# A change to a kernel

A Trainium2 kernel in Tile. Each change is traced through the code before it is run; then its result is given, and at the end why.

## The inputs

From the reference program:

~~~python
D_MODEL = 1024
BATCH = 1
SEQ = 1024
DEPTH = 2
N_A_LAYERS = DEPTH // 2
N_B_LAYERS = DEPTH - N_A_LAYERS
SSM_WIDTH = D_MODEL
GROUP = 16
N_GROUPS = SSM_WIDTH // GROUP
STATE = 64
DT_MIN = 1e-3
DT_MAX = 1e-1
N_HEADS = 16
HEAD_DIM = D_MODEL // N_HEADS
ATTN_WIDTH = N_HEADS * HEAD_DIM
Q_BLOCK = 128
EPS = 1e-6
kernel_name = "yoco_s5_fox_adaln_hybrid"
_drawn_inputs = setup_inputs
def setup_inputs(seed: int = 0) -> dict:
    key = jax.random.key(seed)
    ks = iter(jax.random.split(key, 40))
    f32 = jnp.float32
    def nrm(shape, scale):
        return scale * jax.random.normal(next(ks), shape, f32)
    D, E, G, P, NA, NB = D_MODEL, SSM_WIDTH, N_GROUPS, STATE, N_A_LAYERS, N_B_LAYERS
    AW, H = ATTN_WIDTH, N_HEADS
    inp = {}
    inp['x'] = nrm((BATCH, SEQ, D), 1.0)
    inp['c'] = nrm((BATCH, D), 1.0)
    inp['a_norm_g'] = 1.0 + nrm((NA, D), 0.02)
    inp['a_mod_w'] = nrm((NA, D, 3 * D), 0.5 * D ** -0.5)
    inp['a_mod_b'] = nrm((NA, 3 * D), 0.02)
    inp['a_w_in'] = nrm((NA, D, 2 * E), D ** -0.5)
    inp['a_log_dt'] = jax.random.uniform(next(ks), (NA, G), f32, math.log(DT_MIN), math.log(DT_MAX))
    inp['a_A_re'] = -0.5 + nrm((NA, G, P), 0.01)
    inp['a_A_im'] = math.pi * jnp.broadcast_to(jnp.arange(P, dtype=f32), (NA, G, P)) + nrm((NA, G, P), 0.01)
    inp['a_B_re'] = nrm((NA, G, P, GROUP), (2 * GROUP) ** -0.5)
    inp['a_B_im'] = nrm((NA, G, P, GROUP), (2 * GROUP) ** -0.5)
    inp['a_C_re'] = nrm((NA, G, GROUP, P), 0.5)
    inp['a_C_im'] = nrm((NA, G, GROUP, P), 0.5)
    inp['a_D'] = nrm((NA, E), 1.0)
    inp['a_w_glu'] = nrm((NA, E, E), E ** -0.5)
    inp['a_b_glu'] = nrm((NA, E), 0.02)
    inp['a_w_out'] = nrm((NA, E, D), E ** -0.5)
    inp['kv_norm_g'] = 1.0 + nrm((D,), 0.02)
    inp['kv_mod_w'] = nrm((D, 2 * D), 0.5 * D ** -0.5)
    inp['kv_mod_b'] = nrm((2 * D,), 0.02)
    inp['kv_w'] = nrm((D, 2 * AW + H), D ** -0.5)
    inp['kv_f_bias'] = jax.random.uniform(next(ks), (H,), f32, 1.0, 4.0)
    inp['k_norm_g'] = 1.0 + nrm((HEAD_DIM,), 0.02)
    inp['b_norm_g'] = 1.0 + nrm((NB, D), 0.02)
    inp['b_mod_w'] = nrm((NB, D, 3 * D), 0.5 * D ** -0.5)
    inp['b_mod_b'] = nrm((NB, 3 * D), 0.02)
    inp['b_w_in'] = nrm((NB, D, 2 * AW), D ** -0.5)
    inp['q_norm_g'] = 1.0 + nrm((NB, HEAD_DIM), 0.02)
    inp['b_w_out'] = nrm((NB, AW, D), AW ** -0.5)
    return inp
def setup_inputs(seed=0):
    import zlib
    import numpy as np
    out = dict(_drawn_inputs(seed))
    spreads = {}
    factors = {'a_norm_g': 8.0,
     'a_mod_b': 7.971,
     'a_A_re': 8.0,
     'a_b_glu': 8.0,
     'kv_norm_g': 8.0,
     'kv_mod_b': 8.0,
     'k_norm_g': 8.0,
     'b_norm_g': 8.0,
     'b_mod_b': 7.332,
     'q_norm_g': 8.0}
    for name, (base, spread) in spreads.items():
        noise = np.random.default_rng([zlib.crc32(name.encode()), seed]).standard_normal(out[name].shape)
        drawn = base * np.exp(spread * noise) if base else spread * noise
        out[name] = jnp.asarray(drawn.astype(out[name].dtype))
    for name, factor in factors.items():
        out[name] = (out[name] * factor).astype(out[name].dtype)
    return out
~~~

## The kernel

This version passes the check below. Parts that the changes do not touch are left out, as marked.

~~~python
import itertools
import math
from contextlib import ExitStack
import numpy as np
import concourse.bass as bass
import concourse.tile as tile
from concourse import mybir
from concourse.bass_utils import run_bass_kernel_spmd
from concourse.masks import make_identity
F32 = mybir.dt.float32
F32R = mybir.dt.float32r
BF16 = mybir.dt.bfloat16
AF = mybir.ActivationFunctionType
ALU = mybir.AluOpType
PSUM = bass.MemoryType.PSUM
DRAM = bass.MemoryType.DRAM
P = 128
D = 1024
KT = D // P
L = 1024
NG = 64
GC = 16
NS = 64
TC = 8
NCH = L // TC
NH = 16
HD = 64
HL = L // 2
EPS = 1e-6
BIG = 1e30
MAGIC = 12582912.0
LOOK = 2
U_FIRST = 4
GLU_MOD = 5
F_ROWS, Z_END = 2, 2
Z_FIRST, Z_STEP = 8, 2
ORDER = ((0, 0), (0, 1), (0, 2), (0, 3), (1, 0), (1, 1), (1, 2), (1, 3))
OUT_SEQ = ((0, 0), (1, 0), (0, 1), (1, 1), (2, 0), (2, 1), (3, 0), (3, 1),
           (4, 0), (5, 0), (6, 0), (7, 0), (6, 1), (7, 1), (4, 1), (5, 1))
PI_LO = 3.1415925
def trunk(tc, a, out):
    nc = tc.nc
    V, S, G, T, Q = nc.vector, nc.scalar, nc.gpsimd, nc.tensor, nc.sync
    top = ExitStack()
    with top:
        cst = top.enter_context(tc.tile_pool(name="cst", bufs=1))
        wpool = top.enter_context(tc.tile_pool(name="wpool", bufs=2))
        apool = top.enter_context(tc.tile_pool(name="apool", bufs=1))
        dram = top.enter_context(tc.tile_pool(name="dram", bufs=1, space=DRAM))
        pj = top.enter_context(tc.tile_pool(name="pj", bufs=2, space=PSUM))
        modx = ExitStack()
        modp = modx.enter_context(tc.tile_pool(name="modp", bufs=2, side="right"))
        def ctile(shape, nm, dt=F32):
            return cst.tile(shape, dt, name=nm, tag=nm)
# ... lines 55 to 63 left out
        c_b = modp.tile([P, D], F32, name="c_b", tag="c_b", bufs=1)
        Q.dma_start(out=c_b, in_=a["c"].broadcast_to([P, D]))
        Q.dma_start(out=vecs, in_=a["vecs"])
        vec, at0 = {}, 0
        for nm, w in (("a_g", 8), ("kv_g", 8), ("b_g", 8), ("b_glu", 8), ("kg", 1), ("qg", 1), ("modb", 64)):
            vec[nm] = vecs[:, at0:at0 + w]
            at0 += w
        fb_t = ctile([NH, 1], "fb_t")
        def weight_strip(src, shape, l_eng=None, pool=None):
            raw = (pool or wpool).tile(shape, F32, name="w_raw", tag="w_raw", bufs=2 if pool else 1)
            Q.dma_start(out=raw, in_=src)
            hi = wpool.tile(shape, F32R, name="w_hi", tag="w_hi")
            lo = wpool.tile(shape, F32R, name="w_lo", tag="w_lo")
            split(raw, hi, lo, None, l_eng)
            return hi, lo
        def copy_on(eng, o, i):
            if eng is S:
                S.activation(o, i, AF.Copy)
            elif eng is G:
                G.tensor_scalar(out=o, in0=i, scalar1=1.0, scalar2=0.0, op0=ALU.mult, op1=ALU.add)
            else:
                V.tensor_copy(out=o, in_=i)
        def split(x, hi, lo, h_eng=None, l_eng=None):
            copy_on(h_eng or S, hi, x)
            (l_eng or V).tensor_tensor(out=lo, in0=x, in1=hi.bitcast(F32), op=ALU.subtract)
        def act_tiles(more=0):
            return [[[apool.tile([P, HL + more * i], F32R, name=f"a{p}{k}_{i}", tag=f"a{p}{k}_{i}") for i in range(2)]
                     for k in range(KT)] for p in "HL"]
        def project_part(ps, w, act, half, ks, k0=0, k1=KT - 1):
            for k in ks:
                for n, (wt, at) in enumerate(((0, 0), (0, 1), (1, 0))):
                    T.matmul(ps, w[wt][:, k, :], act[at][k][half], start=(k == k0 and n == 0), stop=(k == k1 and n == 2))
        def project(w, act, half, nm):
            ps = pj.tile([P, HL], F32, name="pj_" + nm, tag="pj")
            project_part(ps, w, act, half, range(KT))
            return ps
        def project_late(w, act, nm):
            ps = [pj.tile([P, HL], F32, name=f"pj_{nm}{i}", tag="pj") for i in range(2)]
            for ks in (range(KT - 1), range(KT - 1, KT)):
                for i in range(2):
                    project_part(ps[i], w, act, i, ks)
            return ps
        S.activation(c_b, c_b, AF.Silu)
        mod = ctile([P, 64], "mod")
        def gemv(mw, n):
            V.tensor_tensor_reduce(out=mw, in0=mw, in1=c_b, scale=1.0, scalar=0.0,
                                   op0=ALU.mult, op1=ALU.add, accum_out=mod[:, n:n + 1])
        def modulate(n0, n1):
            for n in range(n0, n1):
                mw = mwp.tile([P, D], F32, name="modw", tag="modw")
                Q.dma_start(out=mw, in_=a["modw"][n])
                gemv(mw, n)
        def mod_bias(lo, hi, nm):
            t = ctile([P, hi - lo], nm)
            V.tensor_tensor(out=t, in0=mod[:, lo:hi], in1=vec["modb"][:, lo:hi], op=ALU.add)
            return t
        def mod_scale(lo, hi, g, nm):
            t = mod_bias(lo, hi, nm)
            V.scalar_tensor_tensor(out=t, in0=t, scalar=1.0, in1=g, op0=ALU.add, op1=ALU.mult)
            V.tensor_scalar(out=t, in0=t, scalar1=-0.5, scalar2=None, op0=ALU.mult)
            return t
        def neg2_rsqrt(v, r, ps, o):
            S.activation(v, ps, AF.Identity, bias=eps_t)
            S.activation(r, v, AF.Ln)
            S.activation(r, r, AF.Exp, scale=-0.5)
            V.tensor_tensor(out=v, in0=v, in1=r, op=ALU.mult)
            V.tensor_tensor(out=v, in0=v, in1=r, op=ALU.mult)
            V.scalar_tensor_tensor(out=o, in0=v, scalar=-3.0, in1=r, op0=ALU.add, op1=ALU.mult)
        def modulated(x, k, i, s, sh, act, pool=None, l_eng=None):
            sl = slice(HL * i, HL * i + HL)
            h = pool.tile([P, HL], F32, name="hmod", tag="hmod", bufs=2) if pool else x[k][:, sl]
            S.activation(act[0][k][i], x[k][:, sl], AF.Identity, scale=s[:, k:k + 1], bias=sh[:, k:k + 1])
            V.tensor_scalar(out=h, in0=x[k][:, sl], scalar1=s[:, k:k + 1], scalar2=sh[:, k:k + 1], op0=ALU.mult, op1=ALU.add)
            (l_eng or V).tensor_tensor(out=act[1][k][i], in0=h, in1=act[0][k][i].bitcast(F32), op=ALU.subtract)
        z_d = dram.tile([D, 2, HL], F32, name="z_d", tag="z_d")
        u_d = dram.tile([D, TC, NCH], F32, name="u_d", tag="u_d")
        y_d = dram.tile([KT, P, 8 * NCH], F32, name="y_d", tag="y_d")
        def y_rows(e):
            return y_d[e].rearrange("(i c) (g k) -> (c g) i k", c=GC, k=NCH)
        l0 = ExitStack()
        with l0:
            s5 = l0.enter_context(tc.tile_pool(name="s5", bufs=1, reuse_waits="tile"))
            x0x = ExitStack()
            xp = x0x.enter_context(tc.tile_pool(name="xp", bufs=1, reuse_waits="tile"))
            pj0 = x0x.enter_context(tc.tile_pool(name="pj0", bufs=1, space=PSUM, reuse_waits="tile"))
            tmp = x0x.enter_context(tc.tile_pool(name="s5tmp", bufs=1, reuse_waits="tile"))
            are = tmp.tile([P, NG], F32, name="are")
            aim = tmp.tile([P, NG], F32, name="aim")
            ldt = tmp.tile([NG, 1], F32, name="ldt")
# ... lines 153 to 156 left out
            def tt(o, x, y, op, eng=V):
                eng.tensor_tensor(out=o, in0=x, in1=y, op=op)
            def mul(o, x, y, eng=V):
                tt(o, x, y, ALU.mult, eng)
            def halves(nm, top_v, bot_v):
                t = s5.tile([P, 1], F32, name=nm, tag=nm)
                G.memset(t[0:64], top_v)
                G.memset(t[64:128], bot_v)
                return t
# ... lines 166 to 171 left out
            ebase = tmp.tile([P, NG], F32, name="ebase")
            G.memset(ebase, e32)
            def exp_exact(o, y, t, base):
                G.tensor_tensor(out=o, in0=base, in1=y, op=ALU.pow)
                V.tensor_scalar(out=t, in0=y, scalar1=ecorr, scalar2=1.0, op0=ALU.mult, op1=ALU.add)
                mul(o, o, t)
            dt1 = tmp.tile([NG, 1], F32, name="dt1")
            dt1t = tmp.tile([NG, 1], F32, name="dt1t")
            exp_exact(dt1, ldt, dt1t, ebase[0:NG, 0:1])
            ddt = tmp.tile([NG, NG], F32, name="ddt")
            V.tensor_scalar(out=ddt, in0=ident[0:NG, 0:NG], scalar1=dt1, scalar2=None, op0=ALU.mult)
            onest = tmp.tile([NG, P], F32, name="onest")
            G.memset(onest, 1.0)
            dps = pj0.tile([P, NG], F32, name="dps", tag="dps")
            T.matmul(dps[:, 0:NG], onest, ddt, start=True, stop=True)
            dt = tmp.tile([P, NG], F32, name="dt")
            V.tensor_copy(out=dt, in_=dps[:, 0:NG])
            t0 = tmp.tile([P, NG], F32, name="t0")
            mag = tmp.tile([P, NG], F32, name="mag")
            adt = tmp.tile([P, NG], F32, name="adt")
            adt1 = tmp.tile([P, NG], F32, name="adt1")
            mul(adt, are, dt)
            exp_exact(mag, adt, adt1, ebase)
            q2 = q2x = modp.tile([P, L], F32, name="q2x", tag="q2x", bufs=1)
            biz = ctile([P, KT], "biz")
            act = act_tiles(2)
            w01 = [None] * 2
            s_a, sc1, ga = (ctile([P, 8], nm) for nm in ("s_a", "sc1", "ga"))
            V.tensor_scalar(out=sc1, in0=vec["modb"][:, 8:16], scalar1=1.0, scalar2=None, op0=ALU.add)
            V.tensor_scalar(out=ga, in0=vec["a_g"], scalar1=-0.5, scalar2=None, op0=ALU.mult)
            u01 = [[pj0.tile([P, HL], F32, name=f"u{e}_{c}", tag=f"u{e}_{c}") for c in range(2)] for e in range(2)]
            def mod_tile(n):
                mw = xp.tile([P, D], F32, name="mwx", tag="mwx", bufs=4)
                d = Q.dma_start(out=mw, in_=a["modw"][n])
                gemv(mw, n)
                return d
            CH = ((0, 0, 512), (1, 0, 256), (1, 256, 514))
            TOK = (0, 512, 768)
            def in_part(ps, w, c, ks):
                i, c0, c1 = CH[c]
                for k in ks:
                    for n, (wt, at) in enumerate(((0, 0), (0, 1), (1, 0))):
                        T.matmul(ps[:, 0:c1 - c0], w[wt][:, k, :], act[at][k][i][:, c0:c1],
                                 start=(k == 0 and n == 0), stop=(k == KT - 1 and n == 2))
            wu = pj.tile([P, HL], F32, name="wu", tag="pj")
            for _ in range(18):
                T.matmul(wu[:, 0:P], onesm, onesm, start=True, stop=True)
            mps = [pj.tile([P, HL], F32, name=f"msx{i}", tag="pj") for i in range(2)]
            for k in range(KT):
                mod_tile(8 + k)
                xt = xp.tile([P, L], F32, name="xt", tag="xt", bufs=4)
                Q.dma_start(out=xt, in_=a["xT"][:, k, :])
                if k < 2:
                    w01[k] = weight_strip(a["a_w_in"][k], [P, KT, P])
                V.scalar_tensor_tensor(out=s_a[:, k:k + 1], in0=mod[:, 8 + k:9 + k], scalar=sc1[:, k:k + 1], in1=ga[:, k:k + 1],
                                       op0=ALU.add, op1=ALU.mult)
                for i in range(2):
                    hi, xs = act[0][k][i][:, 0:HL], xt[:, HL * i:HL * i + HL]
                    S.activation(hi, xs, AF.Copy, scale=s_a[:, k:k + 1])
                    last_lo = V.scalar_tensor_tensor(out=act[1][k][i][:, 0:HL], in0=xs, scalar=s_a[:, k:k + 1], in1=hi.bitcast(F32),
                                                     op0=ALU.mult, op1=ALU.subtract).ins
                sq = xp.tile([P, L], F32, name="sqx", tag="sqx", bufs=3)
                sq_end = S.activation(sq, xt, AF.Square).ins
                for i in range(2):
                    T.matmul(mps[i], onesm, sq[:, HL * i:HL * i + HL], start=(k == 0), stop=(k == KT - 1))
            for k in range(KT):
                for e in range(2):
                    for c in range(2):
                        in_part(u01[e][c], w01[e], c, (k,))
            for k in range(KT):
                last_mod = mod_tile(k)
                hi, b = act[0][k][1][:, HL:], vec["modb"][:, k:k + 1]
                m = mod[:, k:k + 1].broadcast_to([P, 2])
                S.activation(hi, m, AF.Identity, bias=b)
                V.scalar_tensor_tensor(out=act[1][k][1][:, HL:], in0=m, scalar=b, in1=hi.bitcast(F32),
                                       op0=ALU.add, op1=ALU.subtract)
            with tc.issue_after(sq_end):
                S.preload_act_table_set("natural_log_exp_and_others")
            vx = xp.tile([P, L], F32, name="vx")
            for i in range(2):
                sl = slice(HL * i, HL * i + HL)
                neg2_rsqrt(vx[:, sl], q2[:, sl], mps[i], q2[:, sl])
            def in_chunks(w, nm, bi, done=None, order=(2, 0, 1)):
                for c in order:
                    if done and c < 2:
                        ps = done[c]
                    else:
                        ps = pj.tile([P, HL], F32, name=f"{nm}_{c}", tag="pj")
                        in_part(ps, w, c, range(KT))
                    n = 512 if c == 0 else 256
                    if c == 2:
                        V.tensor_copy(out=bi, in_=ps[:, n:n + 1])
                    yield TOK[c], n, ps
            def u_strip(e, w=None, done=None):
                w = w or weight_strip(a["a_w_in"][e], [P, KT, P])
                ut = s5.tile([P, TC, NCH], F32, name="ut", tag="ut")
                bi = s5.tile([P, 1], F32, name="bi", tag="bi", bufs=3)
                ets = []
                for t0_, n, ps in in_chunks(w, f"u{e}", bi, done, (0, 1, 2) if e == 2 else (2, 0, 1)):
                    et = s5.tile([P, HL], F32, name="et", tag="et", bufs=3)
                    V.tensor_tensor(out=et[:, 0:n], in0=ps[:, 0:n], in1=q2[:, t0_:t0_ + n], op=ALU.mult)
                    ets.append((t0_, n, et))
                    while ets and (e != 2 or t0_ == TOK[2]):
                        a0, m, x = ets.pop(0)
                        S.activation(ut[:, :, a0 // TC:(a0 + m) // TC].rearrange("p j k -> p k j"),
                                     x[:, 0:m].rearrange("p (k j) -> p k j", j=TC), AF.Identity, bias=bi)
                Q.dma_start(out=u_d[P * e:P * e + P], in_=ut)
            def z_strips(*es):
                for e in es:
                    w = weight_strip(a["a_w_in"][8 + e], [P, KT, P], l_eng=V)
                    ez = [s5.tile([P, TC, 64], F32, name=f"ez{i}", tag="et", bufs=3) for i in range(2)]
                    for t0_, n, ps in in_chunks(w, f"z{e}", biz[:, e:e + 1]):
                        i, k0 = t0_ // HL, t0_ % HL // TC
                        S.activation(ez[i][:, :, k0:k0 + n // TC].rearrange("p j k -> p k j"),
                                     ps[:, 0:n].rearrange("p (k j) -> p k j", j=TC), AF.Copy)
                        if k0 == 0:
                            Q.dma_start(out=z_d[P * e:P * e + P, i], in_=ez[i].rearrange("p j k -> p (j k)"))
            for e in range(U_FIRST):
                if e < 2:
                    u_strip(e, w01[e], u01[e])
                else:
                    u_strip(e)
            gate = ExitStack()
            gate.enter_context(tc.issue_after(last_lo))
            th = tmp.tile([P, 8, NG], F32, name="th")
            mul(th[:, 0], aim, dt)
            for i in range(1, 8):
                S.activation(th[:, i], th[:, 0], AF.Copy, scale=float(4 << i))
            ta, tb = (tmp.tile([P, 8, NG], F32, name=f"ang{i}") for i in range(2))
            V.tensor_scalar(out=ta, in0=th, scalar1=1.0 / (2 * math.pi), scalar2=MAGIC, op0=ALU.mult, op1=ALU.add)
            V.tensor_scalar(out=ta, in0=ta, scalar1=MAGIC, scalar2=None, op0=ALU.subtract)
            c1 = 6.28125
            c2 = float(np.float32(np.round((2 * math.pi - c1) * 2 ** 22) / 2 ** 22))
# ... lines 305 to 310 left out
            S.activation(sn, th[:, 0], AF.Sin)
            S.activation(cs, tb[:, 0], AF.Sin, scale=-1.0, bias=hpi)
            turn = ta
            S.activation(turn[:, 1:], th[:, 1:], AF.Copy, scale=1.0 / (2 * math.pi))
            turn = [turn[:, i + 1].unsqueeze(2) for i in range(7)]
            ylo = s5.tile([P, NG, 16], F32, name="ylo", tag="ylo")
            xhi = s5.tile([P, NG, 8], F32, name="xhi", tag="xhi")
# ... lines 318 to 324 left out
            def st(nm, w=NG):
                return s5.tile([P, w], F32, name=nm, tag=nm)
            pwr = s5.tile([P, NG, 9], F32, name="pwr")
            pwi = s5.tile([P, NG, 9], F32, name="pwi")
            mul(pwr[:, :, 1], mag, cs)
            mul(pwi[:, :, 1], mag, sn)
            def cmul(orr, oi, xr, xi, yr, yi, u, w, eng=V):
                mul(u, xr, yr, eng)
                mul(w, xi, yi, eng)
                tt(orr, u, w, ALU.subtract, eng)
                mul(u, xr, yi, eng)
                mul(w, xi, yr, eng)
                tt(oi, u, w, ALU.add, eng)
            pu = tmp.tile([P, NG, 8], F32, name="pu")
            pw = tmp.tile([P, NG, 8], F32, name="pw")
            minb = [s5.tile([P, 8, 8, GC], F32, name="minb0")]
# ... lines 341 to 347 left out
            rvr = s5.tile([P, NG, 7], F32, name="rvr")
            rvi = s5.tile([P, NG, 7], F32, name="rvi")
# ... lines 350 to 356 left out
            den = tmp.tile([P, NG], F32, name="den")
            cr = tmp.tile([P, NG], F32, name="cr")
            ci = tmp.tile([P, NG], F32, name="ci")
            nr = tmp.tile([P, NG], F32, name="nr")
# ... lines 361 to 363 left out
            V.reciprocal(out=den, in_=den)
            V.tensor_scalar(out=nr, in0=pwr[:, :, 1], scalar1=-1.0, scalar2=None, op0=ALU.add)
            mul(cr, nr, are)
            mul(t0, pwi[:, :, 1], aim)
# ... lines 368 to 370 left out
            mul(t0, nr, aim)
            tt(ci, ci, t0, ALU.subtract)
            mul(ci, ci, den)
            bb = s5.tile([P, NG, GC], F32, name="bb", tag="bb")
            bbs = s5.tile([P, NG, GC], F32, name="bbs", tag="bbs")
            x1m = s5.tile([P, NG, GC], F32, name="x1m", tag="x1m")
            x2m = s5.tile([P, NG, GC], F32, name="x2m", tag="x2m")
            with tc.issue_after(last_mod.ins):
                for o, i0, i1 in ((bb, "B_re", "B_im"), (bbs, "B_im", "B_re"), (x1m, "C_re", "C_im"), (x2m, "C_im", "C_re")):
                    Q.dma_start(out=o[0:64], in_=a[i0])
# ... lines 381 to 386 left out
            for gs in (slice(0, 32), slice(32, 64)):
# ... lines 388 to 392 left out
                mul(bbs[:, gs], bbs[:, gs], crb)
                tt(bbs[:, gs], bbs[:, gs], pb, ALU.subtract)
            dsk = s5.tile([GC, NG], F32, name="dsk")
            Q.dma_start(out=fb_t, in_=a["f_bias"])
            Q.dma_start(out=dsk, in_=a["D"])
            x0x.close()
            s5ps = l0.enter_context(tc.tile_pool(name="s5ps", bufs=1, space=PSUM, reuse_waits="tile"))
            sbm = l0.enter_context(tc.tile_pool(name="sbm", bufs=2, reuse_waits="tile"))
            sb = l0.enter_context(tc.tile_pool(name="sb", bufs=2, reuse_waits="tile"))
            minb.append(sbm.tile([P, 8, 8, GC], F32, name="minb1", tag="minb1", bufs=1))
            G.memset(minb[1], 0.0)
            def s5_tables(e):
                cT, sT = (sb.tile([P, 8, NCH], F32, name=nm, tag=nm) for nm in ("cT", "sT"))
                n8 = slice(8 * e, 8 * e + 8)
                sh = [P, 8, 8, 16]
                tt(sT.rearrange("p g (x y) -> p g x y", y=16), xhi[:, n8].unsqueeze(3).broadcast_to(sh),
                   ylo[:, n8].unsqueeze(2).broadcast_to(sh), ALU.add)
                V.tensor_scalar(out=cT, in0=sT, scalar1=MAGIC, scalar2=-MAGIC, op0=ALU.add, op1=ALU.add)
                tt(sT, sT, cT, ALU.subtract)
                S.activation(cT, sT, AF.Abs)
                S.activation(cT, cT, AF.Sin, scale=-2 * PI_LO, bias=hpi)
                S.activation(sT, sT, AF.Sin, scale=tpi)
                return cT, sT
            def s5_matrices(e):
                kev = sbm.tile([GC, 8, 8, GC], F32, name="kev", tag="kev", bufs=1)
                moa = sbm.tile([P, 8, 9, GC], F32, name="moa", tag="moa")
                min_ = sbm.tile([P, 8, P], F32, name="min_", tag="min_", bufs=1)
                ga_ = slice(8 * e, 8 * e + 8)
                dd = sbm.tile([GC, 8, GC], F32, name="dd", tag="dd")
                shd = [GC, 8, GC]
                mul(dd, dsk[:, ga_].unsqueeze(2).broadcast_to(shd), ident[0:GC, 0:GC].unsqueeze(1).broadcast_to(shd))
                for hb in range(2):
                    g0 = 8 * e + 4 * hb
                    gs = slice(g0, g0 + 4)
                    ls = slice(4 * hb, 4 * hb + 4)
                    wm = sbm.tile([P, 4, GC, TC], F32, name="wm", tag="wm", bufs=1)
                    tm = sbm.tile([P, 4, GC, TC], F32, name="tm", tag="tm", bufs=1)
# ... lines 430 to 436 left out
                    tm2 = sbm.tile([P, 4, 8, GC], F32, name="tm2", tag="tm", bufs=1)
# ... lines 438 to 441 left out
                    ps = s5ps.tile([P, 4, P], F32, name="pin", tag="pk", bufs=2)
# ... lines 443 to 445 left out
                    pk = s5ps.tile([P, 4, P], F32, name="pk", tag="pk", bufs=2)
# ... lines 447 to 455 left out
            def swap_halves(o, x, q=S):
                for hh in range(2):
                    q.dma_start(out=o[64 * hh:64 * hh + 64], in_=x[64 - 64 * hh:128 - 64 * hh])
            def s5_run(e, mats, tabs):
                moa, min_, mi = mats
                cT, sT = tabs
                uu = sb.tile([P, 8, NCH], F32, name="uu", tag="uu")
                loaded.append(Q.dma_start(out=uu, in_=u_d[P * e:P * e + P].rearrange("(g c) j k -> (c j) g k", c=GC)).ins)
                def big(nm, bufs=1):
                    return sb.tile([P, 8, NCH], F32, name=nm, tag=nm, bufs=bufs)
                v1, v2 = big("v1"), big("v2")
                for hb in range(2):
                    vp_ = s5ps.tile([P, 4, P], F32, name="vps", tag="vps", bufs=2)
# ... lines 469 to 484 left out
                mul(sT, sT, r3)
                tt(cT, cT, sT, ALU.subtract)
                yb = big("r1", 2)
                for hb in range(2):
                    py = s5ps.tile([P, 4, P], F32, name="py", tag="py", bufs=2)
# ... lines 490 to 495 left out
            mats, tabs, loaded = {}, {}, []
            for o in ("T0 T1 M0 U4 R0 M1 U5 R1 T2 T3 M2 U6 R2 M3 U7 Z0 R3 T4 T5 M4 Z1 R4 M5 Z2 R5 T6 T7 M6 Z3 R6 M7 Z4 R7 Z5 Z67").split():
                e = int(o[1])
                if o[0] == "U":
                    u_strip(e)
                elif o[0] == "Z":
                    z_strips(*map(int, o[1:]))
                elif o[0] == "T":
                    with tc.high_priority():
                        tabs[e] = s5_tables(e)
                elif o[0] == "M":
                    with tc.high_priority():
                        mats[e] = s5_matrices(e)
                else:
                    with tc.high_priority():
                        s5_run(e, mats.pop(e), tabs.pop(e))
            def part(t, i):
                return t[:, :, 64 * i:64 * i + 64]
            def jk(t):
                return t.rearrange("p (j k) -> p j k", j=TC)
            def kj(t):
                return t.rearrange("p (k j) -> p j k", j=TC)
            def split_part(y, k, i):
                S.activation(jk(act[0][k][i]), part(y, i), AF.Copy)
                V.tensor_tensor(out=jk(act[1][k][i]), in0=part(y, i), in1=jk(act[0][k][i].bitcast(F32)), op=ALU.subtract)
            act = act_tiles()
            yls = []
            for k in range(KT):
                pool, tag = ((s5, "bb"), (s5, "bbs"), (s5, "x1m"), (s5, "x2m"), (sbm, "kev"), (s5, "ut"), (sb, "uu"), (sb, "uu"))[k]
                yls.append(pool.tile([P, TC, NCH], F32, name=f"yl{k}", tag=tag, bufs=2 if tag == "uu" else 1))
                with tc.issue_after(loaded[-1]):
                    last_y = Q.dma_start(out=yls[k], in_=y_rows(k)).ins
            for i in range(2):
                for k in range(KT - 1):
                    split_part(yls[k], k, i)
            for i in range(2):
                split_part(yls[KT - 1], KT - 1, i)
            wg = [weight_strip(a["a_w_glu"][e], [P, KT, P], V) for e in range(2)]
            psg = project_late(wg[0], act, "g0_")
        x1_d = dram.tile([D, L], F32, name="x1_d", tag="x1_d")
        mwp = modx.enter_context(tc.tile_pool(name="mwp", bufs=2, side="right", reuse_waits="tile"))
        lx = ExitStack()
        xnp = lx.enter_context(tc.tile_pool(name="xnp", bufs=1, side="right", reuse_waits="tile"))
        x1 = [xnp.tile([P, L], F32, name=f"x1_{k}", tag=f"x1_{k}") for k in range(KT)]
        l0b = ExitStack()
        wvx = ExitStack()
        with l0b:
            ypx = ExitStack()
            yp = ypx.enter_context(tc.tile_pool(name="yp", bufs=1, reuse_waits="tile"))
            wk = l0b.enter_context(tc.tile_pool(name="wk", bufs=2, side="right", reuse_waits="tile"))
            yd = {}
            q2p = yp.tile([P, 2, TC, 64], F32, name="q2p")
            S.activation(q2p, q2x.rearrange("p (h k j) -> p h j k", h=2, j=TC), AF.Copy)
            yt = [yp.tile([P, TC, NCH], F32, name=f"yt{k}", tag=f"yt{k}") for k in range(KT)]
            for e, i in [(e, i) for e in range(KT - 2) for i in range(2)] + [(e, i) for i in range(2) for e in (KT - 2, KT - 1)]:
                if i == 0 and e >= 2:
                    wg.append(weight_strip(a["a_w_glu"][e], [P, KT, P], V, wk))
                sl = slice(HL * i, HL * i + HL)
                zt = wk.tile([P, HL], F32, name="zt2", tag="zt2")
                zs = wk.tile([P, HL], F32, name="zs", tag="zs")
                sg = wk.tile([P, HL], F32, name="sg", tag="sg")
                with tc.issue_after(last_y):
                    Q.dma_start(out=zt, in_=z_d[P * e:P * e + P, i])
                    if i == 0:
                        yd[e] = Q.dma_start(out=yt[e], in_=y_rows(e)).ins
                    elif e < GLU_MOD:
                        with tc.issue_after(yd[e]):
                            modulate(16 + 3 * e, 19 + 3 * e)
                V.tensor_tensor(out=jk(zt), in0=jk(zt), in1=q2p[:, i], op=ALU.mult)
                S.activation(zs, zt, AF.Sigmoid, bias=biz[:, e:e + 1])
                V.scalar_tensor_tensor(out=zs, in0=zt, scalar=biz[:, e:e + 1], in1=zs, op0=ALU.add, op1=ALU.mult)
                ps = project(wg[e], act, i, f"g{e}_{i}") if e else psg[i]
                S.activation(sg, ps, AF.Sigmoid, bias=vec["b_glu"][:, e:e + 1])
                V.tensor_tensor(out=zs, in0=sg, in1=zs, op=ALU.mult)
                V.tensor_tensor(out=part(yt[e], i), in0=part(yt[e], i), in1=jk(zs), op=ALU.mult)
            act = act_tiles()
            for i in range(2):
                for k in range(KT):
                    split_part(yt[k], k, i)
            ypx.close()
            wv = wvx.enter_context(tc.tile_pool(name="wv", bufs=2, reuse_waits="tile"))
            psa = top.enter_context(tc.tile_pool(name="psa", bufs=3, space=PSUM, side="right", reuse_waits="tile"))
            psb = top.enter_context(tc.tile_pool(name="psb", bufs=3, space=PSUM, side="right", reuse_waits="tile"))
            gate_a = mod_bias(16, 24, "gate_a")
            held, acc, seen = {}, [None] * 2, [0, 0]
            for e, i in OUT_SEQ:
                sl = slice(HL * i, HL * i + HL)
                if e not in held:
                    if len(held) == 2:
                        del held[min(held, key=lambda n: held[n][0])]
                    held[e] = (len(seen) + sum(seen), weight_strip(a["a_w_out"][e], [P, KT, P], V, wk))
                xr = wk.tile([P, HL], F32, name="xr", tag="zt2")
                xd = Q.dma_start(out=xr, in_=a["xT"][:, e, sl]).ins
                n = 16 + 3 * GLU_MOD + sum(seen) - 1
                if sum(seen) and n < 40:
                    with tc.issue_after(xd):
                        modulate(n, n + 1)
                ps = project(held[e][1], act, i, f"o{e}_{i}")
                V.scalar_tensor_tensor(out=kj(x1[e][:, sl]), in0=jk(ps), scalar=gate_a[:, e:e + 1], in1=kj(xr),
                                       op0=ALU.mult, op1=ALU.add)
                Q.dma_start(out=x1_d[P * e:P * e + P, sl], in_=x1[e][:, sl])
                sq = wk.tile([P, HL], F32, name="sq1", tag="sg" if seen[i] else "zs" if i else "acc", bufs=1 if seen[i] == 0 and i == 0 else 2)
                sq_end = S.activation(sq, x1[e][:, sl], AF.Square).ins
                if seen[i] == 0:
                    acc[i] = sq
                elif seen[i] < KT - 1:
                    G.tensor_tensor(out=acc[i], in0=acc[i], in1=sq, op=ALU.add)
                else:
                    if i == 0:
                        with tc.issue_after(sq_end):
                            S.preload_act_table_set("natural_log_exp_and_others")
                    mps = pj.tile([P, HL], F32, name=f"ms1_{i}", tag="pj")
                    T.matmul(mps, onesm, acc[i], start=True, stop=False)
                    T.matmul(mps, onesm, sq, start=False, stop=True)
                    v, r = wk.tile([P, HL], F32, name="rv1", tag="zs"), wk.tile([P, HL], F32, name="rr1", tag="sg")
                    neg2_rsqrt(v, r, mps, q2[:, sl])
                seen[i] += 1
        v_d = dram.tile([L, NH, 2 * HD], F32, name="v_d", tag="v_d")
        k_d = dram.tile([2, D, L], F32, name="k_d", tag="k_d")
        q_d = dram.tile([2, D, L], F32, name="q_d", tag="q_d")
        f_d = dram.tile([NH, L], F32, name="f_d", tag="f_d")
        l1a = ExitStack()
        with l1a:
            hp = l1a.enter_context(tc.tile_pool(name="hp", bufs=2, reuse_waits="tile"))
            nhalf = hp.tile([P, 4], F32, name="nhalf", tag="nhalf", bufs=1)
            G.memset(nhalf, -0.5)
            s_kv = mod_scale(32, 40, vec["kv_g"], "s_kv")
            sh_kv = mod_bias(24, 32, "sh_kv")
            act = act_tiles()
            for i in range(2):
                sl = slice(HL * i, HL * i + HL)
                for k in range(KT):
                    (G if k % 2 else V).tensor_tensor(out=x1[k][:, sl], in0=x1[k][:, sl], in1=q2[:, sl], op=ALU.mult)
                    modulated(x1, k, i, s_kv, sh_kv, act, xnp, G if k % 3 == 1 else V)
            wide_dma, last_kl, last_nt = [], [], []
            def wide(src, f_src=None):
                raw = wv.tile([P, KT, 256], F32, name="wvr", tag="wvr", bufs=1)
                wide_dma.append(Q.dma_start(out=raw, in_=src).ins)
                wh = wv.tile([P, KT, 256 + NH], F32R, name="wvh", tag="wvh")
                wl = wv.tile([P, KT, 256 + NH], F32R, name="wvl", tag="wvl")
                S.activation(wh[:, :, 0:256], raw, AF.Copy)
                V.tensor_tensor(out=wl[:, :, 0:256], in0=raw, in1=wh[:, :, 0:256].bitcast(F32), op=ALU.subtract)
                if f_src is not None:
                    rf = wv.tile([P, KT, NH], F32, name="rf", tag="rf", bufs=1)
                    Q.dma_start(out=rf, in_=f_src)
                    split(rf, wh[:, :, 256:], wl[:, :, 256:], V, V)
                return wh, wl
            def token_tile(w, t, nv=256):
                wh, wl = w
                ps = psa.tile([P, 512], F32, name="tkps", tag="psa")
                i, c0 = t // 4, P * (t % 4)
                n = 0
                for k in range(KT):
                    hh, ll = act[0][k][i][:, c0:c0 + P], act[1][k][i][:, c0:c0 + P]
                    for at, wt in ((hh, wh), (hh, wl), (ll, wh)):
                        T.matmul(ps[:, 0:nv], at, wt[:, k, 0:nv], start=(n == 0), stop=(n == 3 * KT - 1))
                        n += 1
                return ps
            flog = wv.tile([P, KT, NH], F32, name="flog", tag="flog", bufs=1)
            def v_tile(qd, w, t):
                nv = 256 + (NH if qd == 0 else 0)
                ps = token_tile(w, t, nv)
                vt = wv.tile([P, 4, 2, HD], F32R, name="vt", tag="vt")
                pv = ps[:, 0:256].rearrange("p (h d) -> p h d", d=HD)
                S.activation(vt[:, :, 0, :], pv, AF.Copy)
                V.tensor_tensor(out=vt[:, :, 1, :], in0=pv, in1=vt[:, :, 0, :].bitcast(F32), op=ALU.subtract)
                if qd == 0:
                    V.tensor_copy(out=flog[:, t, :], in_=ps[:, 256:nv])
                Q.dma_start(out=v_d[P * t:P * t + P, 4 * qd:4 * qd + 4, :], in_=vt.rearrange("p h a d -> p h (a d)").bitcast(F32))
            def qk_tile(w, t):
                ps = token_tile(w, t)
                sq = hp.tile([P, 4, HD], F32, name="hsq", tag="hsq")
                ms = hp.tile([P, 4], F32, name="hms", tag="hms", bufs=3)
                pv = ps[:, 0:256].rearrange("p (h d) -> p h d", d=HD)
                S.activation(sq, pv, AF.Square)
                V.tensor_reduce(out=ms, in_=sq, op=ALU.add, axis=mybir.AxisListType.X)
                G.tensor_scalar(out=ms, in0=ms, scalar1=1.0 / HD, scalar2=EPS, op0=ALU.mult, op1=ALU.add)
                G.tensor_tensor(out=ms, in0=ms, in1=nhalf, op=ALU.pow)
                nt = hp.tile([P, 4, HD], F32, name="hnt", tag="hnt", bufs=5)
                last_nt.append(V.tensor_tensor(out=nt, in0=pv, in1=ms.unsqueeze(2).broadcast_to([P, 4, HD]), op=ALU.mult).ins)
                return nt
            def qk_half(nts, gain, pr0, i, dst):
                for pp in range(2):
                    tr = psb.tile([P, 4, P], F32, name="trps", tag="psb")
# ... lines 680 to 682 left out
                    kh = hp.tile([P, HL], F32R, name="kh", tag="kh")
                    kl = hp.tile([P, HL], F32R, name="kl", tag="kl")
# ... lines 685 to 689 left out
            def forget_gates():
                last = 0.0
                for i in range(2):
                    ft = hp.tile([NH, HL], F32, name="ft", tag="kh")
                    fa = hp.tile([NH, HL], F32, name="fa", tag="kl")
                    ps = psb.tile([P, 512], F32, name="fps", tag="psb")
# ... lines 696 to 708 left out
            for j, job in enumerate(("v0", "v2", "k0", "k2", "q0", "q2")):
                kind, n0 = job[0], int(job[1])
                if job == "q0":
# ... lines 712 to 722 left out
                    at0 = top.enter_context(tc.tile_pool(name="at0", bufs=2, side="right", reuse_waits="tile"))
                    o_t = [at0.tile([P, L], F32, name=f"o_t{e}", tag=f"o_t{e}", bufs=1) for e in range(2)]
# ... lines 725 to 744 left out
        op = top.enter_context(tc.tile_pool(name="op", bufs=1, reuse_waits="tile"))
        o_t += [op.tile([P, L], F32, name=f"o_t{e}", tag=f"o_t{e}") for e in range(2, KT)]
        at_ = top.enter_context(tc.tile_pool(name="at", bufs=2, reuse_waits="tile"))
        msk = at0.tile([P, P], BF16, name="msk", tag="msk", bufs=1)
        G.memset(msk, 0.0)
        G.affine_select(out=msk, in_=msk, compare_op=ALU.is_ge, fill=BIG, base=0, pattern=[[-1, P]], channel_multiplier=1)
        idb = at0.tile([P, P], BF16, name="idb", tag="idb", bufs=1)
        V.tensor_copy(out=idb, in_=ident)
        def head(n):
            kk = at0.tile([P, 2, L], F32R, name="kk", tag="kk")
            for r in range(2):
                G.dma_start(out=kk[HD * r:HD * r + HD], in_=k_d[:, HD * n:HD * n + HD, :].rearrange("a d t -> d a t"))
            qs = at0.tile([P, L], F32R, name="qs", tag="qs")
            for r in range(2):
                G.dma_start(out=qs[HD * r:HD * r + HD], in_=q_d[r, HD * n:HD * n + HD, :])
            vhl = at0.tile([P, KT, P], F32R, name="vhl", tag="vhl")
            G.dma_start(out=vhl, in_=v_d[:, n, :].rearrange("(t p) f -> p t f", p=P))
            fb = at0.tile([P, L], F32, name="fb", tag="fb")
            Q.dma_start(out=fb, in_=f_d[n:n + 1, :].broadcast_to([P, L]))
            return kk, qs, vhl, fb
        def z_strips_b():
            w = weight_strip(a["b_wz"][0], [P, KT, P], l_eng=G)
            for p in range(KT):
                w1 = weight_strip(a["b_wz"][p + 1], [P, KT, P], l_eng=G) if p + 1 < KT else None
                for i in range(2):
                    sl = slice(HL * i, HL * i + HL)
                    ps = pj.tile([P, HL], F32, name=f"zb{p}_{i}", tag="pj")
# ... lines 772 to 777 left out
        def scores(hd, c):
            kk, qs, vhl, fb = hd
            prs = []
            for qi in range(2):
# ... lines 782 to 784 left out
                pr = (at0 if c < 2 else at_).tile([P, 256 * c + 256], F32, name="pr", tag=f"pr{c}")
                mx = None
                cut = nk if nk <= 512 else max(nk - 512, 512) if nk != 640 else 384
                for lo, hi in ((0, cut), (cut, nk))[:2 if nk > 512 else 1]:
# ... lines 789 to 791 left out
                    sp = psb.tile([P, 512], F32, name="sp", tag="psb")
# ... lines 793 to 796 left out
                    m0, mx = mx, at0.tile([P, 1], F32, name="mx", tag="mx", bufs=8)
                    V.tensor_tensor_reduce(out=pr[:, lo:hi], in0=sp[:, 0:w_], in1=fb[:, lo:hi], scale=1.0,
                                           scalar=3e38 if m0 is None else m0, op0=ALU.add, op1=ALU.min, accum_out=mx)
                sm = at0.tile([P, 1], F32, name="sm", tag="sm", bufs=8)
# ... lines 801 to 806 left out
        def values(n, hd, c, prs):
# ... lines 808 to 812 left out
            ov = pj.tile([P, 256], F32, name="ov", tag="pj")
            for b0 in range(0, nb, 4):
                b1 = min(b0 + 4, nb)
                pth = at_.tile([P, 4, 256], F32R, name="pth", tag="pth")
                ptl = at_.tile([P, 4, 256], F32R, name="ptl", tag="ptl")
# ... lines 818 to 820 left out
                for qi in range(2):
                    m = min(b1, 2 * c + qi + 1) - b0
                    tp = psa.tile([P, 4, P], F32, name="tp", tag="psa")
# ... lines 824 to 832 left out
            ob = at_.tile([P, 256], F32, name="ob", tag="ob")
            S.activation(ob[hs], ov[os_], AF.Copy)
            if (p, c // 2) not in ocs:
                ocs[p, c // 2] = at_.tile([P, HL], F32, name="oc", tag="oc", bufs=3)
# ... lines 837 to 844 left out
        def ahead(j):
            n, c = steps[j]
            for m in (n, n + 1):
                if m < NH and m not in hds:
                    hds[m] = head(m)
            return scores(hds[n], c)
        wf, parked, act2, done = {}, {}, [], set((k, 0) for k in range(KT - 2))
        def split_o(k, i):
            split(o_t[k][:, HL * i:HL * i + HL], act2[0][k][i], act2[1][k][i])
        def residual(e, i, park=False):
            xr = at_.tile([P, HL], F32, name="xr2", tag="park" if park else "oc", bufs=2 if park else 3)
            Q.dma_start(out=xr, in_=x1_d[P * e:P * e + P, HL * i:HL * i + HL])
            return xr
        def gated(ps, e, xr):
            V.scalar_tensor_tensor(out=xr, in0=ps, scalar=gate_b[:, e:e + 1], in1=xr, op0=ALU.mult, op1=ALU.add)
        def final(ps, e, i):
            xr = parked.pop((e, i)) if (e, i) in parked else residual(e, i)
            gated(ps, e, xr)
            Q.dma_start(out=out[P * e:P * e + P, HL * i:HL * i + HL], in_=xr)
        def f_tile(e, i, pool=None):
            return (pool or pj).tile([P, HL], F32, name=f"f{e}_{i}", tag="psb" if pool else "pj")
        def wf_(e):
            if e not in wf:
                wf[e] = weight_strip(a["b_w_out"][e], [P, KT, P], G if e < 2 else V)
            return wf[e]
# ... lines 870 to 897 left out
        def some_fill(m):
            for _ in range(m):
                next(fill, None)
# ... lines 901 to 923 left out
        ps = f_tile(0, 1)
# ... lines 925 to 931 left out
def pack(inp):
    f = {k: np.asarray(v) for k, v in inp.items()}
    def strips(w, n=P):
        m = w.shape[1]
        return w.reshape(KT, P, m // n, n).transpose(2, 1, 0, 3)
    def cols(v):
        return v.reshape(-1, P).T
# ... lines 939 to 945 left out
    d = dict(
# ... lines 947 to 952 left out
        f_bias=f["kv_f_bias"].reshape(NH, 1),
# ... lines 954 to 956 left out
        D=f["a_D"].reshape(NG, GC).T,
        a_w_in=strips(f["a_w_in"][0]), a_w_glu=strips(f["a_w_glu"][0]), a_w_out=strips(f["a_w_out"][0]),
# ... lines 959 to 964 left out
def kernel(**inputs):
    import concourse.bacc as bacc
    arrays = pack(inputs)
    nc = bacc.Bacc("TRN2", target_bir_lowering=False, num_devices=1)
    aps = {k: nc.dram_tensor(k, v.shape, mybir.dt.from_np(v.dtype), kind="ExternalInput").ap() for k, v in arrays.items()}
    out = nc.dram_tensor("out_0_dram", (D, L), F32, kind="ExternalOutput").ap()
    with tile.TileContext(nc, schedule_with_timeline_sim=True) as tc:
        trunk(tc, aps, out)
    r = run_bass_kernel_spmd(nc, [arrays], core_ids=[0])
    return np.ascontiguousarray(np.asarray(r.results[0]["out_0_dram"]).T).reshape(1, L, D)
~~~

## The check

Each version is built for the chip and then run in the instruction-level simulator with its race detector on. The run must end, and the outputs must be finite and agree with the reference within bounds. A version can fail by a data race, a semaphore race, a deadlock, NaN or inf, wrong values, a read of memory that it has not written, or a refusal by the build. The simulator fills memory that was never written with NaN and refuses most reads of bytes that still belong to an earlier tile. Tile gives a tile its slot at its first write; tiles of one tag take their slots in the order in which the code first writes them, while other ready work may be reordered; a deadlock over slots is found when the kernel is built. The race detector takes semaphore waits and drains, with what follows from them, as order. Queue order serves between TensorE's matmuls and transposes, except in the row-tile case below; on another engine it does not order a compute instruction's write after an earlier compute instruction's read, whatever the distance. It also counts as data races, when nothing orders them, two engines on one PSUM bank and 32-partition quadrant, reads included; two matmuls from different row tiles of one tiling mode into one bank and quadrant; and two Pool instructions in which different Q7 cores both read or both write the same 16 partitions, the cores being counted from each operand's start partition. A wait on an engine's compute instruction covers its earlier compute instructions. Most reads of SBUF or PSUM bytes last written under another tensor's name are refused, padding included.

## Change 1, to the kernel above

~~~diff
--- before.py
+++ after.py
@@ -219,7 +219,7 @@
             mps = [pj.tile([P, HL], F32, name=f"msx{i}", tag="pj") for i in range(2)]
             for k in range(KT):
                 mod_tile(8 + k)
-                xt = xp.tile([P, L], F32, name="xt", tag="xt", bufs=4)
+                xt = xp.tile([P, L], F32, name="xt", tag="xt", bufs=3)
                 Q.dma_start(out=xt, in_=a["xT"][:, k, :])
                 if k < 2:
                     w01[k] = weight_strip(a["a_w_in"][k], [P, KT, P])
@@ -228,9 +228,9 @@
                 for i in range(2):
                     hi, xs = act[0][k][i][:, 0:HL], xt[:, HL * i:HL * i + HL]
                     S.activation(hi, xs, AF.Copy, scale=s_a[:, k:k + 1])
-                    last_lo = V.scalar_tensor_tensor(out=act[1][k][i][:, 0:HL], in0=xs, scalar=s_a[:, k:k + 1], in1=hi.bitcast(F32),
-                                                     op0=ALU.mult, op1=ALU.subtract).ins
-                sq = xp.tile([P, L], F32, name="sqx", tag="sqx", bufs=3)
+                    V.scalar_tensor_tensor(out=act[1][k][i][:, 0:HL], in0=xs, scalar=s_a[:, k:k + 1], in1=hi.bitcast(F32),
+                                           op0=ALU.mult, op1=ALU.subtract)
+                sq = xp.tile([P, L], F32, name="sqx", tag="sqx", bufs=2)
                 sq_end = S.activation(sq, xt, AF.Square).ins
                 for i in range(2):
                     T.matmul(mps[i], onesm, sq[:, HL * i:HL * i + HL], start=(k == 0), stop=(k == KT - 1))
@@ -238,13 +238,17 @@
                 for e in range(2):
                     for c in range(2):
                         in_part(u01[e][c], w01[e], c, (k,))
+            raw2 = wpool.tile([P, KT, P], F32, name="w_raw", tag="w_raw", bufs=1)
+            Q.dma_start(out=raw2, in_=a["a_w_in"][2])
+            w2 = [xp.tile([P, KT, P], F32R, name=f"w2{i}", tag=f"w2{i}") for i in range(2)]
+            split(raw2, *w2)
             for k in range(KT):
                 last_mod = mod_tile(k)
                 hi, b = act[0][k][1][:, HL:], vec["modb"][:, k:k + 1]
                 m = mod[:, k:k + 1].broadcast_to([P, 2])
                 S.activation(hi, m, AF.Identity, bias=b)
-                V.scalar_tensor_tensor(out=act[1][k][1][:, HL:], in0=m, scalar=b, in1=hi.bitcast(F32),
-                                       op0=ALU.add, op1=ALU.subtract)
+                last_lo = V.scalar_tensor_tensor(out=act[1][k][1][:, HL:], in0=m, scalar=b, in1=hi.bitcast(F32),
+                                                 op0=ALU.add, op1=ALU.subtract).ins
             with tc.issue_after(sq_end):
                 S.preload_act_table_set("natural_log_exp_and_others")
             vx = xp.tile([P, L], F32, name="vx")
@@ -262,24 +266,32 @@
                     if c == 2:
                         V.tensor_copy(out=bi, in_=ps[:, n:n + 1])
                     yield TOK[c], n, ps
-            def u_strip(e, w=None, done=None):
+            def u_norm(ps, t0_, n):
+                et = s5.tile([P, HL], F32, name="et", tag="et", bufs=4)
+                V.tensor_tensor(out=et[:, 0:n], in0=ps[:, 0:n], in1=q2[:, t0_:t0_ + n], op=ALU.mult)
+                return et
+            def u_out(ut, et, t0_, n, bi):
+                S.activation(ut[:, :, t0_ // TC:(t0_ + n) // TC].rearrange("p j k -> p k j"),
+                             et[:, 0:n].rearrange("p (k j) -> p k j", j=TC), AF.Identity, bias=bi)
+            def u_strip(e, w=None, done=None, ets=None):
                 w = w or weight_strip(a["a_w_in"][e], [P, KT, P])
                 ut = s5.tile([P, TC, NCH], F32, name="ut", tag="ut")
                 bi = s5.tile([P, 1], F32, name="bi", tag="bi", bufs=3)
-                ets = []
-                for t0_, n, ps in in_chunks(w, f"u{e}", bi, done, (0, 1, 2) if e == 2 else (2, 0, 1)):
-                    et = s5.tile([P, HL], F32, name="et", tag="et", bufs=3)
-                    V.tensor_tensor(out=et[:, 0:n], in0=ps[:, 0:n], in1=q2[:, t0_:t0_ + n], op=ALU.mult)
-                    ets.append((t0_, n, et))
-                    while ets and (e != 2 or t0_ == TOK[2]):
-                        a0, m, x = ets.pop(0)
-                        S.activation(ut[:, :, a0 // TC:(a0 + m) // TC].rearrange("p j k -> p k j"),
-                                     x[:, 0:m].rearrange("p (k j) -> p k j", j=TC), AF.Identity, bias=bi)
+                for t0_, n, ps in in_chunks(w, f"u{e}", bi, done, (2,) if ets else (2, 0, 1)):
+                    u_out(ut, u_norm(ps, t0_, n), t0_, n, bi)
+                for x in ets or ():
+                    u_out(ut, *x, bi)
                 Q.dma_start(out=u_d[P * e:P * e + P], in_=ut)
+            u2 = []
+            for c in range(2):
+                ps = pj.tile([P, HL], F32, name=f"u2_{c}", tag="pj")
+                in_part(ps, w2, c, range(KT))
+                n = 512 - 256 * c
+                u2.append((u_norm(ps, TOK[c], n), TOK[c], n))
             def z_strips(*es):
                 for e in es:
                     w = weight_strip(a["a_w_in"][8 + e], [P, KT, P], l_eng=V)
-                    ez = [s5.tile([P, TC, 64], F32, name=f"ez{i}", tag="et", bufs=3) for i in range(2)]
+                    ez = [s5.tile([P, TC, 64], F32, name=f"ez{i}", tag="et", bufs=4) for i in range(2)]
                     for t0_, n, ps in in_chunks(w, f"z{e}", biz[:, e:e + 1]):
                         i, k0 = t0_ // HL, t0_ % HL // TC
                         S.activation(ez[i][:, :, k0:k0 + n // TC].rearrange("p j k -> p k j"),
@@ -289,6 +301,8 @@
             for e in range(U_FIRST):
                 if e < 2:
                     u_strip(e, w01[e], u01[e])
+                elif e == 2:
+                    u_strip(e, w2, None, u2)
                 else:
                     u_strip(e)
             gate = ExitStack()
@@ -393,8 +407,9 @@
                 mul(bbs[:, gs], bbs[:, gs], crb)
                 tt(bbs[:, gs], bbs[:, gs], pb, ALU.subtract)
             dsk = s5.tile([GC, NG], F32, name="dsk")
-            Q.dma_start(out=fb_t, in_=a["f_bias"])
-            Q.dma_start(out=dsk, in_=a["D"])
+            with tc.issue_after(last_mod.ins):
+                Q.dma_start(out=fb_t, in_=a["f_bias"])
+                Q.dma_start(out=dsk, in_=a["D"])
             x0x.close()
             s5ps = l0.enter_context(tc.tile_pool(name="s5ps", bufs=1, space=PSUM, reuse_waits="tile"))
             sbm = l0.enter_context(tc.tile_pool(name="sbm", bufs=2, reuse_waits="tile"))
~~~

### Trace

1. The diff, in order.
 - `xt` goes from 4 slots to 3; `sqx` goes from 3 to 2 (4096 bytes a slot, pool `xp`).
 - `last_lo` leaves the k loop's head-column subtract.
 - `raw2` takes tag `w_raw`; `w2` adds two [P, 8, 128] tiles in `xp` (tags `w20`, `w21`), filled by `split`.
 - `last_lo` now names the VectorE write of `act[1][k][1][:, HL:]`.
 - `u_strip` is divided into `u_norm` and `u_out`, with an `ets` argument; tag `et` goes from 3 slots to 4.
 - `u2` runs chunks 0 and 1 of strip 2 early through tag `pj`.
 - `ez` follows with `bufs=4`.
 - Strip 2 is called with `w2, None, u2`.
 - The `fb_t` and `dsk` loads are issued after `last_mod.ins`.

2. `xt` and `sqx`. Does anything keep an old one alive? `xt` of trip k is read by two scaled copies, two subtracts and the Square, all in trip k. `sq` is read by that trip's two matmuls into `mps`. Trip 0 takes `xt` slot 0 and `sq` slot 0; trip 3 waits for trip 0's `xt` readers; trip 2 waits for trip 0's matmuls; trip 7 waits on trips 4 and 5. Every wait points to an earlier trip, so only overlap shrinks.

3. `raw2` and `w2`: who writes before the first read? `Q.dma_start(out=raw2, ...)` fills all of `raw2`. In the order of tag `w_raw` it is third, after the two `weight_strip` calls of trips 0 and 1, whose `raw` is released by their splits. `split(raw2, *w2)` passes `hi=w2[0]`, `lo=w2[1]`: ScalarE copies into `hi`, VectorE subtracts `hi.bitcast(F32)` into `lo`. Both outputs are F32R SBUF tiles, as in `weight_strip`. `in_part` then reads `w[wt][:, k, :]` with wt 0 or 1, inside [P, 8, 128]. The next `w_raw` user is strip 3, after the split. Closed.

4. Does `w2` outlive its pool? The readers are the u2 matmuls and `u_strip(2, w2, None, u2)`, which runs in the `for e in range(U_FIRST)` loop, before `x0x.close()`. The space then goes to `sbm` and `sb`, whose first writers Tile orders after the readers. The high-priority T0 can only wait for these matmuls; they need nothing from T0. No circle is visible.

5. PSUM tag `pj`, 2 slots. The sequence of first writes is wu, msx0, msx1, u2_0, u2_1, u0_2, u1_2, u2_2, then strip 3. u2_0 waits for `neg2_rsqrt` to read `mps[0]` by its Identity activation; that stands earlier in the code. u2_1 likewise waits for `mps[1]`. u0_2 waits for `u_norm` of u2_0, which needs only `q2[:, 0:512]`, and `q2` comes from `neg2_rsqrt`. The chain ends. Each tile is [P, 512] F32, exactly one 2 KiB bank, and `u01` lives in `pj0`, so no two open groups share a bank.

6. The chunks. For c=0, `CH` gives (0, 0, 512) and `n = 512 - 0`; for c=1, (1, 0, 256) and n=256 at TOK 512. `q2` slices are 0:512 and 512:768. With `ets`, the order is `(2,)`: c=2 is (1, 256, 514), 258 columns, `ps[:, 256:257]` goes to `bi`, and `q2[:, 768:1024]` is used. Output columns are 96:128, then 0:64 and 64:96, so all 128 of `ut` are written before its DMA. `bi` is copied before the yield, hence before all three `u_out`. `u_out(ut, *x, bi)` unpacks (et, t0_, n) in the signature's order. Strips other than 2 keep (2, 0, 1).

7. Could tag `et` deadlock? First writes are u2's two, strip 0's three, strip 1's three, strip 2's third. The u2 tiles hold two slots until strip 2. Strip 0 takes the remaining two; its third tile needs a release. Would it have to take the slot of the first u2 tile? Slots come from a free pool, so the slot released by strip 0's first `u_out` serves, and that activation needs only its `et`, `bi` and `ut`. Strip 1 cycles through the same two slots. Strip 2's chunk-2 tile takes one of them, and its `u_out` then frees the u2 pair. `ut` has one slot, freed by each strip's DMA, with no need of a later `et`. No cycle. In `z_strips` two `ez` of 2048 bytes fit four slots; the release by DMA remains.

8. The gate. `last_lo` is the VectorE subtract of the tail columns for k=7. The gate's VectorE instructions get an edge behind it. Does `last_lo` need anything inside the gate? It needs `mod[:, 7:8]` from `gemv`, `hi` from ScalarE, and `vec`; `mwx` slots are freed by earlier `gemv` calls. All precede the gate. It is an order edge only, and data dependences are still tracked. The gate's close is in lines left out, but the diff leaves it alone.

9. `fb_t` and `dsk`. Both DMAs are on `Q`, as is `last_mod`, which only waits on a `mwx` slot. `dsk` is read in `s5_matrices`, `fb_t` later; the tracked dependence stands. No cycle.

10. Space. `xp` changes by −4096 −4096 +8192 = 0. Pool `s5` grows by 2048. The tight time is after `x0x.close()`. In bytes: `wpool` 20480; `apool` 16 × (2048 + 2080) = 66048; `modp` 8192. Printed `s5`: `ylo` 4096, `xhi` 2048, `pwr`/`pwi` 4608, `minb0` 4096, `rvr`/`rvi` 3584, four of 4096, `dsk` 256, `ut` 4096, `et` 8192, `bi` 96, together 47456. Printed `sbm`: 4096 + 4096 + 9216 + 4096 + 1024 + 2048 + 2048 = 26624. Printed `sb`: tables 16384, `uu` 8192, `v1`/`v2` 8192, `r1` 8192, together 40960. Visible constants come to about 2080. The total is 211840, against the roughly 208 KiB that the Trainium skill's SBUF page gives as usable: about 1,000 left for small tiles in omitted lines (`st` gives 256 each, `halves` 32 each). The margin is thin but positive on the printed lines; this stays a residual risk.

11. Weighing. No race, unwritten read or cycle was found. The riskiest new access is the pair of early `et` tiles held across strips 0 and 1, closed by four slots and allocation from a free pool. The remaining doubt is the 2048 bytes in `s5`, where a refusal by the build would come first of all. The forecast is that it passes.

Verdict before the run: it passes the check (chance of passing: 83 in 100).

### Result

The version passed the check.

## Why change 1 passed

A near version deadlocked:

~~~text
DeadlockException: Deadlock detected!
Tile w_raw_656 (needed by I-657, InstDMACopy from kernel.py::74) is waiting for a slot of tag 'w_raw' (without tag= or offset=, a tile's tag is its name) of pool 'wpool' (bufs=1); all of that tag's slots are held by w_raw_432.
Tile w_hi_434 (needed by I-436, InstActivation from kernel.py::81) is waiting for a slot of tag 'w_hi' (without tag= or offset=, a tile's tag is its name) of pool 'wpool' (bufs=2); all of that tag's slots are held by w_hi_219, w_hi_239.
[cut]
~~~

From that version to this one:

~~~diff
--- before.py
+++ after.py
@@ -220,5 +220,5 @@
             for k in range(KT):
                 mod_tile(8 + k)
-                xt = xp.tile([P, L], F32, name="xt", tag="xt", bufs=4)
+                xt = xp.tile([P, L], F32, name="xt", tag="xt", bufs=3)
                 Q.dma_start(out=xt, in_=a["xT"][:, k, :])
                 if k < 2:
@@ -231,5 +231,5 @@
                     V.scalar_tensor_tensor(out=act[1][k][i][:, 0:HL], in0=xs, scalar=s_a[:, k:k + 1], in1=hi.bitcast(F32),
                                            op0=ALU.mult, op1=ALU.subtract)
-                sq = xp.tile([P, L], F32, name="sqx", tag="sqx", bufs=3)
+                sq = xp.tile([P, L], F32, name="sqx", tag="sqx", bufs=2)
                 sq_end = S.activation(sq, xt, AF.Square).ins
                 for i in range(2):
@@ -239,5 +239,8 @@
                     for c in range(2):
                         in_part(u01[e][c], w01[e], c, (k,))
-            w2 = weight_strip(a["a_w_in"][2], [P, KT, P])
+            raw2 = wpool.tile([P, KT, P], F32, name="w_raw", tag="w_raw", bufs=1)
+            Q.dma_start(out=raw2, in_=a["a_w_in"][2])
+            w2 = [xp.tile([P, KT, P], F32R, name=f"w2{i}", tag=f"w2{i}") for i in range(2)]
+            split(raw2, *w2)
             for k in range(KT):
                 last_mod = mod_tile(k)
~~~

The riskiest place is where strip 2's weights live while chunks 0 and 1 run early. Tag `w_hi` has two slots, filled by `w01[0]` and `w01[1]`. Both stay in use until strips 0 and 1 run chunk 2, because `in_chunks` calls `in_part` there on `w`.

Those chunk-2 tiles follow `u2_0` and `u2_1` in tag `pj`, which has two slots. The `u2` matmuls read `w2`. A third `w_hi` tile would therefore wait for matmuls that wait, through `pj`, for `u2`, which waits for that tile.

The near version's `w2 = weight_strip(a["a_w_in"][2], [P, KT, P])` does this. Its message has `w_hi_434` waiting on `w_hi_219` and `w_hi_239`, which are likely the two `w01` strips. `w_raw_656` waits on `w_raw_432`, likely strip 2's raw tile, whose split could not run. The `pj` leg comes from the code; the printed part of the message does not show it.

Here `w2 = [xp.tile(...)]` under tags `w20` and `w21` needs no `w_hi` or `w_lo` slot. `split(raw2, *w2)` can run at once and frees `raw2`. The deciding rule comes from the code and message: when all of a tag's slots are held, at least one of them must be released by work that does not depend on the waiting tile.

On a chip. No chip run of this version is shown, and a pass in the simulator leaves that open.

The trace in hindsight. Step 3 with step 5 decided it: `w2` is filled in its own `xp` tags, and the `pj` chain ends. The trace never asked why `w2` is not in `w_hi`, whose two slots `w01` holds, so the main risk was closed only in part.

Step 5 is false in "which needs only `q2[:, 0:512]`": `u_norm` also reads `ps`, so it needs the 24 matmuls (8 × 3) that read `w2`. That omitted leg closes the near version's cycle.

Step 10's printed sums recount to 211840; its open doubt about space is settled by the build. Step 8 left the gate's close to omitted lines, and step 10 left out unprinted tiles; the pass settles both for this version.

To carry over. When a projection is moved ahead of others that still need their weights, check whether its weight tile shares a full tag with them, and follow the holders' remaining matmuls through the PSUM tag for a path back to the new tile.
